# A change to a kernel

A Trainium2 kernel in Tile. Each change is traced through the code before it is run; then its result is given, and at the end why.

## The inputs

From the reference program:

~~~python
D_MODEL = 1024
BATCH = 1
SEQ = 2048
DEPTH = 2
GRID_W = 64
CTX_LEN = 256
EPS = 1e-6
ROPE_THETA = 10000.0
Q_BLOCK = 128
A_HEADS = 8
A_NOPE = 64
A_ROPE = 32
A_V = 64
A_QK = A_NOPE + A_ROPE
KV_LORA = 256
Q_LORA = 768
A_WIDTH = A_HEADS * A_V
B_HEADS = 4
B_DK = 64
B_DV = 128
B_KW = B_HEADS * B_DK
B_WIDTH = B_HEADS * B_DV
GATE_RANK = 16
GATE_TAU = 16.0
CHUNK = 64
C_HEADS = 16
C_HD = 64
C_WIDTH = C_HEADS * C_HD
WIN_ROWS = 8
WIN_COLS = 16
EVEN_SPLITS = (Q_LORA, KV_LORA, A_ROPE, A_WIDTH, B_KW, B_KW, B_WIDTH, 2 * GATE_RANK, B_WIDTH)
EVEN_IN = sum(EVEN_SPLITS)
ODD_IN = 4 * C_WIDTH
N_EVEN = (DEPTH + 1) // 2
N_ODD = DEPTH // 2
kernel_name = "hybrid_mla_gla_natten_prefix_dit"
_drawn_inputs = setup_inputs
def setup_inputs(seed: int = 0) -> dict:
    key = jax.random.key(seed)
    ks = jax.random.split(key, 23)
    D = D_MODEL
    def normal(i, shape, s=1.0):
        return s * jax.random.normal(ks[i], shape, jnp.float32)
    def gain(i, shape):
        return 1.0 + normal(i, shape, 0.05)
    return {
        "x": normal(0, (BATCH, SEQ, D)),
        "c": normal(1, (BATCH, D)),
        "ctx": normal(2, (BATCH, CTX_LEN, D)),
        "c_ctx": normal(3, (D,)),
        "norm_g": gain(4, (DEPTH, D)),
        "ada_w": normal(5, (DEPTH, D, 3 * D), 0.5 * D ** -0.5),
        "ada_b": normal(6, (DEPTH, 3 * D), 0.02),
        "ev_w_in": normal(7, (N_EVEN, D, EVEN_IN), D ** -0.5),
        "ev_q_norm": gain(8, (N_EVEN, Q_LORA)),
        "ev_w_uq": normal(9, (N_EVEN, Q_LORA, A_HEADS * A_QK), Q_LORA ** -0.5),
        "ev_kv_norm": gain(10, (N_EVEN, KV_LORA)),
        "ev_w_ukv": normal(11, (N_EVEN, KV_LORA, A_HEADS * (A_NOPE + A_V)), KV_LORA ** -0.5),
        "ev_q_gain": gain(12, (N_EVEN, A_QK)),
        "ev_k_gain": gain(13, (N_EVEN, A_QK)),
        "ev_gate_w": normal(14, (N_EVEN, 2, GATE_RANK, B_KW), GATE_RANK ** -0.5),
        "ev_gate_b": normal(15, (N_EVEN, 2, B_KW), 0.1),
        "ev_gla_norm": gain(16, (N_EVEN, B_WIDTH)),
        "ev_w_out": normal(17, (N_EVEN, A_WIDTH + B_WIDTH, D), (A_WIDTH + B_WIDTH) ** -0.5),
        "od_w_in": normal(18, (N_ODD, D, ODD_IN), D ** -0.5),
        "od_q_gain": gain(19, (N_ODD, C_HD)),
        "od_k_gain": gain(20, (N_ODD, C_HD)),
        "od_rpb": normal(21, (N_ODD, C_HEADS, 2 * WIN_ROWS - 1, 2 * WIN_COLS - 1), 0.1),
        "od_w_out": normal(22, (N_ODD, C_WIDTH, D), C_WIDTH ** -0.5),
    }
def setup_inputs(seed=0):
    import zlib
    import numpy as np
    out = dict(_drawn_inputs(seed))
    spreads = {}
    factors = {'ctx': 3.381,
     'norm_g': 4.144,
     'ada_b': 3.806,
     'ev_q_norm': 8.0,
     'ev_w_uq': 6.519,
     'ev_kv_norm': 8.0,
     'ev_q_gain': 8.0,
     'ev_k_gain': 8.0,
     'ev_gate_b': 8.0,
     'ev_gla_norm': 7.983,
     'od_q_gain': 8.0,
     'od_k_gain': 8.0,
     'od_rpb': 8.0}
    for name, (base, spread) in spreads.items():
        noise = np.random.default_rng([zlib.crc32(name.encode()), seed]).standard_normal(out[name].shape)
        drawn = base * np.exp(spread * noise) if base else spread * noise
        out[name] = jnp.asarray(drawn.astype(out[name].dtype))
    for name, factor in factors.items():
        out[name] = (out[name] * factor).astype(out[name].dtype)
    return out
~~~

## The kernel

This version passes the check below. Parts that the changes do not touch are left out, as marked.

~~~python
import numpy as np
from contextlib import ExitStack
import concourse.bacc as _bacc
import concourse.bass as bass
import concourse.tile as tile
from concourse import mybir
from concourse.bass_utils import run_bass_kernel_spmd
from concourse.masks import make_identity
F32 = mybir.dt.float32
F32R = mybir.dt.float32r
AF = mybir.ActivationFunctionType
ALU = mybir.AluOpType
AX = mybir.AxisListType
PSUM = bass.MemoryType.PSUM
P = 128
D = 1024
KD = D // P
SEQ = 2048
CTX = 256
T = SEQ + CTX
NT = T // P
NCT = CTX // P
# ... lines 23 to 37 left out
    n, w, _ = AXES[ax]
# ... lines 39 to 55 left out
def pieces(kind, ax, g, a, n):
    blocks, u = BLOCKS[kind][ax], AXES[ax][2]
    out = []
    for p in range(n):
# ... lines 60 to 62 left out
        else:
            out.append([p, i, 1])
    return out
Q_TABLE = [(g, c, *rect("q", g, c)[0], *rect("q", g, c)[1]) for g in (0, 1, 3) for c in (0, 1, 3)]
class Kern:
    HALF = slice(0, 512), slice(512, D)
    def __init__(self, tc, nc, ins, scr):
# ... lines 70 to 75 stand in the diff
        return es.enter_context(self.tc.tile_pool(name=name, bufs=bufs, space=space, **kw))
    def tl(self, pool, shape, tag, dt=F32, bufs=None):
        self.n += 1
        kw = {} if bufs is None else {"bufs": bufs}
        return pool.tile(shape, dt, tag=tag, name=f"{tag}_{self.n}", **kw)
    def act(self, out, in_, func=AF.Copy, **kw):
        return self.nc.scalar.activation(out, in_, func, **kw)
    def load(self, out, in_):
        with self.tc.issue_after(self.chain.ins) if self.chain else ExitStack():
            self.chain = self.nc.sync.dma_start(out, in_)
        return self.chain
    def mm3(self, out, lhs, rhs, ks, start=True, stop=True):
        lh, ll = lhs
# ... lines 89 to 94 left out
    def mm3_steps(self, out, lhs, rhs, ks, start=True, stop=True):
        lh, ll = lhs
        rh, rl = rhs
        n = len(ks)
        for j, k in enumerate(ks):
            self.nc.tensor.matmul(out, lh(k), rh(k), start=start and j == 0, stop=False)
            self.nc.tensor.matmul(out, lh(k), rl(k), start=False, stop=False)
            yield self.nc.tensor.matmul(out, ll(k), rh(k), start=False, stop=stop and j == n - 1)
    def weave(self, main, side, ratio, lag, head=0):
        due, done, over = -float(head * ratio), [], 0.0
        while True:
            with ExitStack() as es:
                n = len(done) - lag - 1 + int(over)
                if n >= 0:
                    es.enter_context(self.tc.issue_after(done[min(n, len(done) - 1)].ins))
                if next(main, self) is self:
                    break
            self.pump()
            due += ratio
            while due >= 1:
                due -= 1
                r = next(side, None)
                if r is None:
                    over += 1
                else:
                    done.append(r)
        for _ in side:
            pass
    def held(self, steps):
        while True:
            with self.tc.issue_after(self.evicted.ins):
                if next(steps, self) is self:
                    return
            yield
# ... lines 129 to 134 left out
    def turn(self, n):
        while n and self.later:
            if next(self.later[0], self) is self:
                self.later.pop(0)
            else:
                n -= 1
    def drain(self):
        while self.ahead:
            for _ in self.ahead.pop(0):
                pass
    @staticmethod
    def cells(tiles, js, keep=lambda t, j: True, head=2, tail=2):
        n = len(tiles)
        groups = [tiles[:head]] + [[t] for t in tiles[head : n - tail]] + [tiles[n - tail :]]
        return [(t, j) for g in groups for j in js for t in g if keep(t, j)]
    def stream(self, cells, hT, cell, prep, done=None):
        last = {}
        for n, (t, j) in enumerate(cells):
            last["t", t] = last["j", j] = n
        tiles = list(dict.fromkeys(t for t, _ in cells))
        for t in tiles[: self.hbufs]:
            if t not in hT:
                hT[t] = prep(t)
        for n, (t, j) in enumerate(cells):
            yield from cell(t, j)
            if last["j", j] == n and done:
                done(j)
            if last["t", t] == n:
                i = tiles.index(t) + self.hbufs
                if i < len(tiles) and tiles[i] not in hT:
                    del hT[t]
                    hT[tiles[i]] = prep(tiles[i])
# ... lines 167 to 171 left out
    def consts(self, es):
# ... lines 173 to 175 left out
        self.ident = self.tl(cp, [P, P], "ident")
# ... lines 177 to 189 left out
        self.act(th[:], cond[:], AF.Tanh, scale=0.5)
        nc.vector.scalar_tensor_tensor(out=th[:], in0=th[:], scalar=1.0, in1=cond[:], op0=ALU.add, op1=ALU.mult)
        nc.vector.tensor_scalar(out=self.condT[:], in0=th[:], scalar1=0.5, scalar2=None, op0=ALU.mult)
        self.pick = self.tl(cp, [P, 2, 2], "pick")
        nc.gpsimd.memset(self.pick[:], 0.0)
        for c in range(2):
            nc.gpsimd.memset(self.pick[:, c, c : c + 1], 1.0)
# ... lines 197 to 202 stand in the diff
        nc.sync.dma_start(bias[:], self.i["ada_bc"])
        wide = self.tl(sp, [P, KD, 64], "cond64", bufs=1)
        nc.gpsimd.memset(wide[:], 0.0)
        nc.vector.tensor_copy(wide[:, :, :2], self.condT[:])
        sel = self.tl(sp, [P, 2], "adasel", bufs=1)
        nc.vector.tensor_tensor(out=sel[:], in0=self.ident[:, :2], in1=self.ident[:, 64:66], op=ALU.add)
        for n, b in enumerate((0, 2, 1, 3)):
            ps = self.tl(pp, [P, 512], tags[0], bufs=2)
            for hf in range(2):
                w = self.tl(sp, [P, 4, 512], "adaw", bufs=8)
                nc.sync.dma_start(w[:], self.i["ada_w"][0, :, b, hf * 4 : hf * 4 + 4, :])
                for k in range(4):
                    r = slice((k % 2) * 64, (k % 2) * 64 + 64)
                    nc.tensor.matmul(ps[r, :], wide[:, hf * 4 + k, :], w[:, k, :], start=hf == 0 and k < 2, stop=hf == 1 and k > 1)
            row = self.tl(sp, [P, 512], "adarow", bufs=2)
            self.act(row[:], ps[:])
            pt = self.tl(pp, [P, 512], tags[1], bufs=2)
# ... lines 220 to 249 left out
    def ada_row(self, l, b, ps, sp, pp, tag):
# ... lines 251 to 253 left out
        row = br
        nc.vector.tensor_tensor(out=row[:], in0=ps[:2, :], in1=br[:], op=ALU.add)
        if b < 4:
            pt = self.tl(pp, [P, 512], tag, bufs=2)
# ... lines 258 to 270 left out
    def prep_pool(self, es, name, side, bufs, wbufs):
        self.prp = self.pool(es, name, bufs=2, side=side, reuse_waits="tile")
        self.hbufs, self.wbufs = bufs, wbufs
    def prep(self, l, t, src, pp, tag, last=None, xp=None):
        parts = None if l else self.parts()
        return self.modulate(l, t, *self.transposed(t, src, pp, tag, xp, parts), last)
    def parts(self):
        return [self.tl(self.prp, [P, KD, P], "h" + z, F32R, bufs=self.hbufs) for z in ("hi", "lo")]
    def transposed(self, t, src, pp, tag, xp, parts):
        nc, sp = self.nc, self.prp
# ... lines 281 to 284 left out
        ps = [self.tl(pp, [P, 4, P], tag[0], bufs=tag[1]) for _ in range(2)]
        if parts:
            self.act(parts[1][:].rearrange("p k t -> p (k t)"), x[:], AF.Square, accum_out=ss[:, 0:1])
            self.rpow(ss[:, 1:2], ss[:, 0:1], 1.0 / D, EPS)
            nc.vector.tensor_scalar(out=x[:], in0=x[:], scalar1=ss[:, 1:2], scalar2=None, op0=ALU.mult)
        else:
            for g in range(2):
                self.act(ps[g][:].rearrange("p k t -> p (k t)"), x[:, self.HALF[g]], AF.Square, accum_out=ss[:, g : g + 1])
            nc.gpsimd.tensor_scalar(out=ss[:, 1:2], in0=ss[:, 0:1], scalar1=ss[:, 1:2], scalar2=EPS * D, op0=ALU.add, op1=ALU.add)
            nc.gpsimd.tensor_tensor(out=ss[:, 1:2], in0=ss[:, 1:2], in1=self.mhalf[:, :1], op=ALU.pow)
            nc.vector.tensor_scalar(out=x[:], in0=x[:], scalar1=ss[:, 1:2], scalar2=D ** 0.5, op0=ALU.mult, op1=ALU.mult)
        for k in range(KD):
            nc.tensor.transpose(ps[k // 4][:, k % 4, :], x[:, k * P : k * P + P], self.ident[:])
# ... lines 298 to 304 stand in the diff
        h = x[:].rearrange("p (k t) -> p k t", k=KD)
        for g in range(2):
            s = slice(g * 4, g * 4 + 4)
            half = ps[g][:] if last else h[:, s, :]
            for k in range(4):
                b = g * 4 + k
# ... lines 311 to 320 stand in the diff
        nc, sp = self.nc, self.prp
        if (l, t) == (1, NT - 1):
            parts = self.parts()
            for n, y in enumerate(parts):
                nc.sync.dma_start(y[:].rearrange("p k t -> p (k t)").bitcast(F32), self.HL[n])
            return parts
        x = self.tl(sp, [P, D], "x", bufs=1)
        nc.sync.dma_start(x[:], self.H[l, t])
        h = x[:].rearrange("p (k t) -> p k t", k=KD)
        hi = self.tl(sp, [P, KD, P], "hhi", F32R, bufs=self.hbufs)
        lo = self.tl(sp, [P, KD, P], "hlo", F32R, bufs=self.hbufs)
        self.act(hi[:], h)
        nc.vector.tensor_tensor(out=lo[:], in0=h, in1=hi[:], op=ALU.subtract)
        return hi, lo
    def split_w(self, *a, **kw):
        d = {}
        for _ in self.split_steps(d, 0, *a, **kw):
            pass
        return d[0]
    def split_steps(self, dst, key, wp, src, K, cols, tag, step, rows=None, stage=None, place=None, after=None):
        nc = self.nc
        sp, bufs, width = stage or (self.prp, self.wbufs, cols)
        if place is None:
            place = [self.tl(wp, [P, K, cols], tag + z, F32R, bufs=1) for z in "hl"]
        hi, lo = dst[key] = place
# ... lines 346 to 362 left out
    def even_latent(self, ws, wrest, kept):
# ... lines 364 to 369 left out
        with ExitStack() as es:
            pp = self.pool(es, "epA", bufs=2, space=PSUM, reuse_waits="tile")
            px = ("px", 2)
            hT, lat, nat, win = {}, {}, {}, {}
            with ExitStack() as es2:
                st = self.pool(es2, "adaS", side="left", reuse_waits="tile")
# ... lines 376 to 502 left out
            def fin(t):
                qn, kn = nat.pop(t)
                for z, (src, da, dc) in enumerate(((qn, self.QA, self.QC), (kn, self.KA, self.KC))):
                    col = 2 * z + (0 if t < NCT else 1)
                    for h2 in range(2):
# ... lines 508 to 519 left out
                        hs, ts = slice(h2 * 4, h2 * 4 + 4), slice(t * P, t * P + P)
# ... lines 521 to 527 left out
            ada = self.ada_steps([(0, 4), (0, 5)] + [(1, b) for b in range(6)], sp, pp, "tp")
            def first(t, j):
# ... lines 530 to 536 left out
            ahead = (_ for j in (2, 3, 4) for _ in self.rest_steps(wrest, j, ws, f"W{j - 2}"))
            for s in range(NT + 2):
# ... lines 539 to 548 left out
                for f, d in ((up, 1), (fin, 2)):
                    if s >= NT - 1:
                        for _ in zip(range(3), ahead):
                            pass
                        if f == fin and s >= NT:
                            first(NT - 1, s - NT + 2)
                            first(NT - 2, s - NT + 2)
                    if 0 <= s - d < NT:
                        f(s - d)
    REST = [512, 512, 352, 352, 352]
    def rest_steps(self, dst, j, wp, tag):
# ... lines 560 to 565 stand in the diff
        self.x1 = self.scr("x1", (T, D), F32)
        with ExitStack() as es:
            wp = self.pool(es, "ewB", side="left", reuse_waits="tile")
# ... lines 569 to 574 stand in the diff
                w = self.REST[j]
                ps = self.tl(pp, [P, 512], "gm")
                yield from self.mm3_steps(ps[:, :w], (lambda k: hi[:, k, :], lambda k: lo[:, k, :]),
                                          (lambda k: wh[:, k, :], lambda k: wl[:, k, :]), range(KD))
                u = self.tl(sp, [P, 512], "u", bufs=4)
                if j < 2:
                    self.evicted = self.last_tanh = self.act(u[:], ps[:], AF.Tanh, scale=0.5)
                    nc.vector.scalar_tensor_tensor(out=u[:], in0=u[:], scalar=1.0, in1=ps[:], op0=ALU.add, op1=ALU.mult)
                else:
                    self.evicted = self.act(u[:, :w], ps[:, :w])
                if j == 0:
                    pt = self.tl(pp, [P, 4, P], "tp", bufs=1)
# ... lines 587 to 591 left out
                elif j == 1:
                    st = nc.gpsimd.dma_start(self.Un[t, :, 1056:], u[:])
# ... lines 594 to 597 left out
            cells = self.cells(list(range(NT))[::-1], (2, 3, 4, 0, 1), lambda t, j: j not in (2, 3) or t < NT - 2)
            gemms = self.stream(cells, hT, cell, lambda t: self.reload(0, t))
            def maxes():
                for h in range(A_HEADS):
# ... lines 602 to 606 left out
                    for t in range(NT):
# ... lines 608 to 612 left out
                        for n, k0 in enumerate(range(0, lim, 512)):
                            w = min(512, lim - k0)
                            ps = self.tl(pp, [P, 512], "mx", bufs=5)
# ... lines 616 to 620 left out
                    ps = self.tl(pp, [P, 512], "mx", bufs=5)
                    mm = nc.tensor.transpose(ps[:NT, :P], mc[:], self.ident[:])
                    r = self.tl(sp, [P, P], "mr", F32R, bufs=1)
                    self.act(r[:NT], ps[:NT, :P], AF.Copy, scale=-1.0)
# ... lines 625 to 630 stand in the diff
    def gla(self, gp, gs, g1, gd, pp, tag, spare):
        nc = self.nc
        g = nc.gpsimd
        H = 4
        self.gQ = self.scr("gQ", (NT, P, 512), F32)
        self.gO = self.scr("gO", (NT, P, 512), F32)
        raw = self.tl(gs, [P, 512], "ge")
        nc.sync.dma_start(raw[:97], self.i["gate_w"])
        nc.sync.dma_start(raw[97:98], self.i["gate_w"][96:97])
# ... lines 640 to 652 left out
        bank = lambda: self.tl(pp, [P, 512], tag, bufs=2)
        z4 = lambda a: a.rearrange("p (h z d) -> p h z d", z=2, h=H)
        low, us, logs, tiles, turned, scores, rows = {}, {}, {}, {}, {}, {}, {}
        def fetch(c):
            if c >= NT:
                return
            u = self.tl(gs, [P, 32], "glr")
            nc.sync.dma_start(u[:], self.Un[c, :, 1024:1056])
            u3 = low[c] = self.tl(gs, [P, 3, 32], "gu3")
            g.tensor_copy(u3[:], u[:].unsqueeze(1).to_broadcast([P, 3, 32]))
# ... lines 663 to 715 left out
        def turn(c):
            qt, kt = tiles[c][2:]
            qT = self.tl(gs, [P, H, P], "gqT")
            kT = self.tl(g1, [P, H, P], "gkT", bufs=1)
            for dst, src, sc in ((qT, qt, 0.125), (kT, kt, 1.0)):
                ps = bank()
                for h in range(H):
                    self.woven = nc.tensor.transpose(ps[:, h * P : h * P + P], src[:, h * P : h * P + P], self.ident[:])
                self.act(dst[:].rearrange("p h t -> p (h t)"), ps[:], AF.Copy, scale=sc)
            nc.sync.dma_start(self.gQ[c], qT[:].rearrange("p h t -> p (h t)"))
            turned[c] = qT, kT
# ... lines 727 to 865 left out
    def finish(self, av, dacc, zt, dst, w, ap, pp, tag, lnp=None, bufs=(1, 2), out=None):
# ... lines 867 to 883 left out
    def even_attention(self, ap, pp, side):
# ... lines 885 to 887 left out
        W = TT * P
# ... lines 889 to 893 left out
        K, L, V = {}, {}, {}
        dma = lambda out, in_: nc.sync.dma_start(out.bitcast(F32), in_)
        def parts(j, p):
            return ((0, W // 2), (W // 2, W)) if j + p == 0 else ((0, W),)
# ... lines 898 to 919 left out
        def load(*gens):
            for g in gens:
                for _ in g:
                    pass
# ... lines 924 to 935 left out
        pend, late, O, sums = [], [], {}, {}
# ... lines 937 to 953 left out
        def place(kinds, mm, *marks):
            nonlocal want
            if want not in kinds:
                return mm
            self.woven = mm
            with ExitStack() as es:
                for x in (mm, *marks):
                    es.enter_context(self.tc.issue_after(x.ins))
                want = next(side, None)
            return self.woven
# ... lines 964 to 992 left out
        early, mm, added = {}, None, None
        for j in range(4):
# ... lines 995 to 1007 left out
            for nb, (q0, w, kts) in enumerate(blocks):
                if nb in early:
                    Q = early.pop(nb)
# ... lines 1011 to 1051 left out
        for _ in side:
# ... lines 1053 to 1057 left out
    def even_mix(self, e1, win, hT):
        nc = self.nc
        self.RT = self.scr("RT", (KD, P, T), F32)
        with ExitStack() as es:
# ... lines 1062 to 1070 left out
                def unit(place=None):
                    u = len(w)
                    if raw:
                        if u < 2:
                            x = self.tl(g1, [P, 1024], "gu", F32R)
                            place = x[:, :512], x[:, 512:1024]
                        elif u < 13:
                            place = [self.tl(q, [P, 512], t, F32R, bufs=1)[:] for q, t in places[2 * u - 4 : 2 * u - 2]]
                        else:
                            place = [self.tl(pre["ld"], [P, 512], "wo" + z, F32R)[:] for z in "hl"]
                        self.split_unit(w, u, raw.pop(), place)
                        u += 1
                    if u < 2 * KD - 1:
                        raw.append(self.load_unit(u, self.tl(g1, [P, 512], "gG", bufs=2)))
# ... lines 1085 to 1109 left out
            ws = [self.pool(e1, "owS", side="left", reuse_waits="tile")]
# ... lines 1111 to 1113 left out
        ws.append(self.pool(e1, "owT", side="left", reuse_waits="tile"))
# ... lines 1115 to 1120 left out
        hi, lo = place
# ... lines 1122 to 1132 left out
    def project_steps(self, hi, lo, x, g, w, bank, y, dst, ks=range(KD), split=KD):
        nc = self.nc
        ps, runs = {}, [(n, 0, split) for n in range(2)] + [(n, split, KD) for n in range(2)] if split < KD else [(n, 0, KD) for n in range(2)]
# ... lines 1136 to 1151 left out
    H4 = KD // 2
    def weight_sums(self, a, b, t1, t2, t3):
        dif = lambda o, x, y: self.nc.vector.tensor_tensor(out=o, in0=x, in1=y, op=ALU.subtract)
# ... lines 1155 to 1165 left out
        lo, hi = slice(0, self.H4), slice(self.H4, KD)
        tt = lambda o, x, y, op: self.nc.vector.tensor_tensor(out=o, in0=x, in1=y, op=op)
# ... lines 1168 to 1191 left out
        self.done = result(W, s1, 0, 0)
        yield
        prod(U, part(h["B"], 0), w["T3"], False)
        self.done = result(U, s5, 1, 1)
        yield
        prod(V, h["S4"], w["B22"], False)
        self.done = result(V, u2, 0, 1)
        yield
        prod(U, part(h["B"], 1), w["T4"], False)
        self.done = result(U, None, 1, 0)
# ... lines 1202 to 1211 left out
    def even_output(self, w, sp, pp, pre, win, hT, ws):
        nc, h4, ld, prp = self.nc, self.H4, pre["ld"], self.prp
# ... lines 1214 to 1218 left out
        bank = lambda: self.tl(pp, [P, 512], "pj", bufs=4)
        parts = lambda: [self.tl(sp, [P, KD, P], "pr" + c, F32R)[:] for c in "hl"]
        plain = lambda k0, n: [[x[:, 0, :] for x in w[k, n]] for k in range(k0, k0 + h4)]
# ... lines 1222 to 1236 left out
        late, sums = [], weights7()
# ... lines 1238 to 1248 left out
        for _ in sums:
# ... lines 1250 to 1261 left out
        def result(t):
            def f(ps, x, row, n):
                x, done = self.pair_result(ps, x, gates[0][:, self.HALF[n]], y)
# ... lines 1265 to 1267 left out
        ops, self.mm = pair(PLAIN), None
# ... lines 1269 to 1273 left out
        ahead = self.od_steps(win, 2, ws, lambda: self.done)
        for t in range(PLAIN, NT - 2, 2):
            end = t + 4 == NT
            if not end:
                ops = pair(t + 2)
# ... lines 1279 to 1291 left out
        for _ in ahead:
            pass
        ahead = self.od_steps(win, 3, ws, lambda: self.done)
# ... lines 1295 to 1308 left out
    def od_steps(self, dst, j, ws, after=None):
        n = self.OD_PLACE[j]
        return self.split_steps(dst, j, ws[n // 2], self.i["w_od"][:, j], KD, 512, f"w{n}", 1, after=after)
    def odd_qk(self, ws, win, hT):
        nc = self.nc
        self.V1c = self.scr("V1c", (2, P, NCT, 512), F32)
        self.V1 = self.scr("V1", (2, SEQ, 512), F32)
        self.Q1 = self.scr("Q1", (2, 8, P, SEQ), F32)
        self.K1 = self.scr("K1", (8, P, T), F32)
        self.K1t = self.scr("K1t", (2, 8, P, T), F32)
        with ExitStack() as es:
# ... lines 1320 to 1324 left out
            self.later += [self.od_steps(win, j, ws, lambda: self.done) for j in (0, 1)]
            pend, kt = [], {}
# ... lines 1327 to 1333 stand in the diff
                steps = self.mm3_steps(ps[:], (lambda k: hi[:, k, :], lambda k: lo[:, k, :]),
                                       (lambda k: wh[:, k, :], lambda k: wl[:, k, :]), range(KD))
                for n, _ in enumerate(steps):
                    if n == 5 and pend and (len(pend) > 1 or j == 4):
                        fin(*pend.pop(0))
                    yield
                if j == 4:
                    n = self.tl(sp, [P, 512], "onat", bufs=3)
                    self.done = self.act(n[:], ps[:].rearrange("p h d -> p (h d)"))
                    self.store_v(t, 0, n)
                    self.turn(3)
# ... lines 1345 to 1355 left out
            def fin(t, j, n):
# ... lines 1357 to 1376 left out
                g, r0 = divmod(2 * (t - NCT), 8)
# ... lines 1378 to 1380 left out
                for r in range(2):
                    oh, ol = (x[:].rearrange("p i (c b r) -> p i r c b", c=4, r=8)[:, :, r0 + r] for x in kt[j])
                    self.act(oh, view(ps, 2)[:, :, r], AF.Copy, scale=qkg[:, z : z + 1])
                    nc.vector.scalar_tensor_tensor(out=ol, in0=view(ps, 2)[:, :, r], scalar=qkg[:, z : z + 1],
                                                   in1=view(hi, 2)[:, :, r], op0=ALU.mult, op1=ALU.subtract)
                if r0 == 6:
                    store_k(kt.pop(j), j0, CTX + g * 512, 512)
# ... lines 1388 to 1395 stand in the diff
                pass
# ... lines 1397 to 1402 stand in the diff
        if t < NCT:
            self.nc.gpsimd.dma_start(self.V1c[f, :, t, :], v[:])
            return
        g, a = divmod(2 * (t - NCT), 8)
        for r in range(2):
            self.nc.gpsimd.dma_start(self.V1[f].rearrange("(q a) d -> a q d", a=8)[a + r, g * 64 : g * 64 + 64, :], v[r * 64 : r * 64 + 64])
    def odd_vz(self, ws, win, hT):
# ... lines 1410 to 1449 stand in the diff
                    nc.vector.memset(z[64 - i * 64 : 128 - i * 64].bitcast(F32), 0.0)
            def row(h, mc):
                pt = self.tl(pp, [P, 512], "mx", bufs=5)
                nc.tensor.transpose(pt[:16, :P], mc[:], self.ident[:])
                r = self.tl(mp, [P, P], "mr", F32R, bufs=1)
                self.act(r[:16], pt[:16, :P], AF.Copy, scale=-1.0)
# ... lines 1456 to 1458 left out
            tabs, kind = {}, (0, 1, 1, 3)
            def table(h, g):
# ... lines 1461 to 1466 stand in the diff
                    with self.tc.issue_after(self.wload.ins):
# ... lines 1468 to 1485 stand in the diff
                        if c % 2 == 1:
                            nc.vector.tensor_reduce(out=m[:, R - 1 : R + 1, 0], in_=pc[:], axis=AX.X, op=ALU.max)
                        (r0, nr), (c0, w) = rect("q", g, c)
                        ps = self.tl(pp, [P, 512], "mx", bufs=5)
                        a, n, d = even(c0, w)
# ... lines 1491 to 1513 stand in the diff
        NR, NC = (len(b) for b in BLOCKS["k"])
        with ExitStack() as es:
            self.ln_exp(self.last_tanh, es)
            gp, rp, fp, ep, mp, pad, *sets, lp = pools
            pp = self.pool(es, "oaPS", bufs=2, space=PSUM, reuse_waits="tile")
            units = [("l", n, 0) for n in range(16)]
            for n, at in enumerate((0, 3, 8, 14)):
                units[at:at] = [("c", n, u) for u in range(2)]
            both = lambda: self.tl(pp, [P, 2, 512], "st", bufs=2)
            halves = []
            def bank():
                if not halves:
                    ps = both()
                    halves.extend([ps[:, 0], ps[:, 1]])
                return halves.pop(0)
# ... lines 1529 to 1540 left out
            def part(name, j):
                src, n, w = {"q": (self.Q1, j, SEQ), "k": (self.K1t, j, T)}[name]
# ... lines 1543 to 1549 left out
            def values(j):
                V = self.tl(sets[j % 2], [P, NT, P], "ov", bufs=1)
# ... lines 1552 to 1555 left out
            def table(j):
                tab = self.tl(sets[j % 2], [P, 2, NR, NC], "tab", bufs=1)
                self.load(tab[:], self.i["rpb_k"][2 * j : 2 * j + 2].rearrange("i p (r c) -> p i r c", r=NR))
                return tab
# ... lines 1560 to 1566 left out
            def sums(acc, bb, n=1):
# ... lines 1568 to 1647 left out
            def split():
                for k in range(KD):
                    for n in range(2):
                        hi, lo = wout[k, n]
                        self.project_split(raw[k][:, n * 512 : n * 512 + 512], hi, lo)
                        wout[k, n] = [x.unsqueeze(1) for x in (hi, lo)]
                        yield
# ... lines 1655 to 1778 left out
            def parts(t, r):
                hi, lo = two((t + 1) % 2)
                self.project_split(r[:], hi, lo)
                return hi, lo
# ... lines 1783 to 1879 left out
    def build(self, es, out):
        self.out = out
        self.consts(es)
        with ExitStack() as e0:
            self.prep_pool(e0, "prp0", "right", 2, 2)
            ws = self.pool(e0, "ewS", side="left", reuse_waits="tile")
# ... lines 1886 to 1909 left out
    row = np.zeros((2, 32), np.float32)
# ... lines 1911 to 1913 left out
        row[z] = g[64:]
# ... lines 1915 to 1924 left out
    parts = [r[:, :, :512], r[:, :, 1568:], r[:, :, 512:864], r[:, :, 864:1216], r[:, :, 1216:1568]]
# ... lines 1926 to 1942 left out
    for kind in "kq":
        off, bad = [], []
        for ax, (_, w, u) in enumerate(AXES):
# ... lines 1946 to 1967 left out
    ins = {k: nc.dram_tensor(k, v.shape, mybir.dt.from_np(v.dtype), kind="ExternalInput").ap() for k, v in arrays.items()}
    out = nc.dram_tensor("out_0_dram", (1, SEQ, D), F32, kind="ExternalOutput").ap()
    with tile.TileContext(nc, schedule_with_timeline_sim=True) as tc:
        scr = lambda name, shape, dt: nc.dram_tensor(name, shape, dt, kind="Internal").ap()
# ... lines 1972 to 1975 left out
~~~

## The check

Each version is built for the chip and then run in the instruction-level simulator with its race detector on. The run must end, and the outputs must be finite and agree with the reference within bounds. A version can fail by a data race, a semaphore race, a deadlock, NaN or inf, wrong values, a read of memory that it has not written, or a refusal by the build. The simulator fills memory that was never written with NaN and refuses most reads of bytes that still belong to an earlier tile. Tile gives a tile its slot at its first write; tiles of one tag take their slots in the order in which the code first writes them, while other ready work may be reordered; a deadlock over slots is found when the kernel is built. The race detector takes semaphore waits and drains, with what follows from them, as order. Queue order serves between TensorE's matmuls and transposes, except in the row-tile case below; on another engine it does not order a compute instruction's write after an earlier compute instruction's read, whatever the distance. It also counts as data races, when nothing orders them, two engines on one PSUM bank and 32-partition quadrant, reads included; two matmuls from different row tiles of one tiling mode into one bank and quadrant; and two Pool instructions in which different Q7 cores both read or both write the same 16 partitions, the cores being counted from each operand's start partition. A wait on an engine's compute instruction covers its earlier compute instructions. Most reads of SBUF or PSUM bytes last written under another tensor's name are refused, padding included.

## Change 1, to the kernel above

~~~diff
--- before.py
+++ after.py
@@ -70,6 +70,7 @@
         self.tc, self.nc, self.i, self.scr = tc, nc, ins, scr
         self.n = 0
         self.ahead, self.later, self.calls, self.chain = [], [], 0, None
+        self.pw = {}
     def pool(self, es, name, bufs=1, space=None, **kw):
         if space is None:
             return es.enter_context(self.tc.tile_pool(name=name, bufs=bufs, **kw))
@@ -197,6 +198,7 @@
         self.gates = self.scr("gates", (2, 2, D), F32)
         self.H = self.scr("H", (2, NT, P, D), F32)
         self.HL = self.scr("HL", (2, P, D), F32)
+        self.Tw = self.scr("Tw", (7, P, 2, self.H4, 512), F32)
     def ada_first(self, sp, pp, tags):
         nc = self.nc
         bias = self.tl(sp, [P, 2, KD], "adabc", bufs=1)
@@ -298,7 +300,7 @@
         return x, ps, parts
     def modulate(self, l, t, x, ps, parts, last=None):
         nc = self.nc
-        hi, lo = last or parts or self.parts()
+        hi, lo = (last and last[:2]) or parts or self.parts()
         if last:
             lo = self.tl(self.prp, [P, D], "x", F32R, bufs=1)[:].rearrange("p (k t) -> p k t", k=KD)
         c = 1 if t < NCT else 0
@@ -311,10 +313,14 @@
                 self.act(half[:, k, :], ps[g][:, k, :], AF.Identity, scale=self.modA[l][:, b, c : c + 1], bias=self.modB[l][:, b, c : c + 1])
             nc.vector.tensor_copy(hi[:, s, :], half)
             nc.vector.tensor_tensor(out=lo[:, s, :], in0=half, in1=hi[:, s, :], op=ALU.subtract)
+            if last:
+                y = last[2]()
+                self.act(y[:].rearrange("p (k t) -> p k t", k=4), half)
+                nc.scalar.dma_start(self.H[l, t, :, self.HALF[g]], y[:])
         if last:
             for n, y in enumerate((hi, lo)):
                 nc.scalar.dma_start(self.HL[n], y.rearrange("p k t -> p (k t)").bitcast(F32))
-        elif l == 0 or t < NT - 3:
+        else:
             nc.scalar.dma_start(self.H[l, t], x[:])
         return hi, lo
     def reload(self, l, t):
@@ -560,6 +566,41 @@
         o, w = sum(self.REST[:j]), self.REST[j]
         src = self.i["w_rest"][:, KD * o : KD * (o + w)].rearrange("p (k c) -> p k c", k=KD)
         return self.split_steps(dst, j, wp, src, KD, w, tag, 2)
+    def sum_steps(self, sp):
+        nc, g = self.nc, self.nc.gpsimd
+        dif = lambda o, x, y: g.tensor_tensor(out=o[:], in0=x[:], in1=y[:], op=ALU.subtract)
+        for k in range(self.H4):
+            for c in (slice(0, 256), slice(256, 512)):
+                def load(name, n, kk):
+                    x = self.tl(sp, [P, 256], "ts" + name, bufs=1)
+                    nc.sync.dma_start(x[:], self.i["w_od"][:, 6 + n, kk, c])
+                    return x
+                def split(n, x):
+                    y = self.tl(sp, [P, 2, 256], "tsp", F32R, bufs=2)
+                    self.act(y[:, 0, :], x[:])
+                    dif(y[:, 1:2, :].rearrange("p z c -> p (z c)"), x, y[:, 0:1, :].rearrange("p z c -> p (z c)"))
+                    g.dma_start(self.Tw[n, :, :, k, c], y[:].bitcast(F32))
+                u0, u1, v1 = load("a", 0, k), load("b", 1, k), load("c", 1, k + self.H4)
+                yield
+                split(0, u0)
+                yield
+                dif(u0, u1, u0)
+                yield
+                split(1, u0)
+                yield
+                dif(u1, v1, u1)
+                split(5, v1)
+                yield
+                split(4, u1)
+                dif(v1, v1, u0)
+                v0 = load("a", 0, k + self.H4)
+                yield
+                split(2, v1)
+                yield
+                split(3, v0)
+                dif(v0, v0, v1)
+                yield
+                split(6, v0)
     def even_rest(self, ws, win, hT):
         nc = self.nc
         self.zaT = self.scr("zaT", (4, P, T), F32)
@@ -569,6 +610,7 @@
             sp = self.pool(es, "esB", bufs=2, side="left", reuse_waits="tile")
             pp = self.pool(es, "epB", bufs=2, space=PSUM, reuse_waits="tile")
             self.ahead += [self.held(self.rest_steps(win, 0, ws, "WU")), self.held(self.rest_steps(win, 1, wp, "wr1"))]
+            self.ahead.append(self.held(self.sum_steps(sp)))
             def cell(t, j):
                 hi, lo = hT[t]
                 wh, wl = win[j]
@@ -625,6 +667,7 @@
                     nc.gpsimd.dma_start(self.QM[h].rearrange("(t p) -> t p", p=P), r[:NT].bitcast(F32))
                     yield mm
             self.weave(gemms, maxes(), 1.06, 30, 20)
+            self.drain()
     @staticmethod
     def back_order():
         return list(range(NCT - 1, -1, -1)) + list(range(NT - 1, NCT - 1, -1))
@@ -1327,7 +1370,7 @@
             prep = lambda t, last=None: self.prep(1, t, self.x1, pp, ("px", 2), last, (sp, "hx") if t == 2 else None)
             def cell(t, j):
                 if (t, j) == (NT - 3, 3):
-                    hT[NT - 1] = prep(NT - 1, [self.tl(sp, [P, KD, P], "hx", F32R, bufs=1)[:], None])
+                    hT[NT - 1] = prep(NT - 1, [self.tl(sp, [P, KD, P], "hx", F32R, bufs=1)[:], None, lambda: self.tl(sp, [P, 512], "onat", bufs=3)])
                 hi, lo = hT[t]
                 wh, wl = win[j]
                 ps = self.tl(pp, [P, 8, 64], "gm", bufs=3)
@@ -1388,8 +1431,9 @@
             def store_k(parts, j0, o, w):
                 for u, x in enumerate(parts):
                     nc.gpsimd.dma_start(self.K1t[u, j0 : j0 + 4, :, o : o + w].rearrange("j p t -> p j t"), x[:].bitcast(F32))
-            nxt = {2: 4, 3: 5, 0: 6, 1: 7}
-            done = lambda j: j in nxt and self.later.append(self.od_steps(win, nxt[j], ws, lambda: self.done))
+            nxt = {2: lambda: self.od_steps(win, 4, ws, lambda: self.done), 3: lambda: self.od_steps(win, 5, ws, lambda: self.done),
+                   0: lambda: self.gate_weights((0, 1), ws), 1: lambda: self.gate_weights((2, 3), ws)}
+            done = lambda j: j in nxt and self.later.append(nxt[j]())
             cells = self.cells(list(range(NT - 3)), (2, 3, 0, 1), lambda t, j: j > 1 or t >= NCT, 1, 0)
             cells += [(t, j) for t in range(NT - 3, NT) for j in (2, 3)] + [(t, j) for j in (0, 1, 4) for t in range(NT - 3, NT)]
             for _ in self.stream(cells, hT, cell, prep, done):
@@ -1397,6 +1441,13 @@
             del hT[NT - 1]
             while pend:
                 fin(*pend.pop(0))
+    PARTS = ["w2h", "w2l", "w3h", "w3l", "w0h", "w1h", "w1l"]
+    def gate_weights(self, parts, ws):
+        for i in parts:
+            x = self.pw[i] = self.tl(ws[int(self.PARTS[i][1]) // 2], [P, 2, self.H4, 512], self.PARTS[i], F32R, bufs=1)
+            self.wload = self.nc.sync.dma_start(x[:].bitcast(F32), self.Tw[i])
+            for _ in range(6):
+                yield
     def by_tile(self, out, in_):
         self.act(out.rearrange("d (c r b) -> d r c b", c=4, r=8), in_.rearrange("d (r c b) -> d r c b", r=8, c=4))
     def store_v(self, t, f, v):
@@ -1410,40 +1461,151 @@
         nc = self.nc
         self.z1 = self.scr("z1", (KD, P, SEQ), F32)
         self.M1 = self.scr("M1", (16, SEQ), F32)
-        place, width = {}, {0: 0, 1: 0, 3: 0}
+        spot, width = {}, {0: 0, 1: 0, 3: 0}
         for g, c, _, nr, _, nk in Q_TABLE:
-            place[g, c] = width[g]
+            spot[g, c] = width[g]
             width[g] += nr * nk
         start = {0: 0, 1: width[0], 3: width[0] + width[1]}
         with ExitStack() as es:
             sp = self.pool(es, "osB", bufs=2, side="left", reuse_waits="tile")
             mp = self.pool(es, "omB", bufs=2, side="left", reuse_waits="tile")
             pp = self.pool(es, "opB", bufs=2, space=PSUM, reuse_waits="tile")
+            again, used, units = 100, [0], list(range(NCT, NT, 2))
+            spots, filled = [], [0]
+            sums = self.tl(sp, [P, 512], "zs", bufs=1)[:]
+            def place():
+                if not spots:
+                    return self.tl(sp, [P, 512], "ovz", bufs=3)[:]
+                filled[0] += 1
+                return spots[filled[0] % 4]
+            def bank():
+                used[0] += 1
+                return self.tl(pp, [P, 512], f"sv{used[0] % 3}", bufs=1)[:]
             def cell(t, j):
                 hi, lo = hT[t]
                 wh, wl = win[j]
-                ps = self.tl(pp, [P, 512], "gm")
-                yield from self.mm3_steps(ps[:], (lambda k: hi[:, k, :], lambda k: lo[:, k, :]),
+                ps = bank()
+                yield from self.mm3_steps(ps, (lambda k: hi[:, k, :], lambda k: lo[:, k, :]),
                                           (lambda k: wh[:, k, :], lambda k: wl[:, k, :]), range(KD))
-                n = self.tl(sp, [P, 512], "ovz", bufs=3)
-                if j < 6:
-                    self.done = self.act(n[:], ps[:])
-                    self.store_v(t, j - 4, n)
-                    self.turn(3)
+                t %= again
+                n = place()
+                self.done = self.act(n, ps)
+                self.store_v(t, j - 4, n)
+                if j == 5 and t >= NCT:
+                    o = (t - NCT) * P
+                    nc.scalar.dma_start(self.out[o : o + P, :], self.x1[CTX + o : CTX + o + P, :])
+                self.turn(3)
+            ops, raw, due = [], {}, []
+            def fetch(n, name):
+                if n < len(units):
+                    row, z = {"a": 0, "b": 1}[name[0]], int(name[1])
+                    src = self.H[1, units[n] + row].rearrange("p (z c) -> z p c", z=2)[z]
+                    nc.sync.dma_start(raw[name][n % len(raw[name])], src)
+            def operand(n, i):
+                for x in due:
+                    fetch(*x)
+                due.clear()
+                if n >= len(units):
                     return
-                self.done = self.last_tanh = self.act(n[:], ps[:], AF.Tanh, scale=0.5)
-                self.turn(3)
-                nc.vector.scalar_tensor_tensor(out=n[:], in0=n[:], scalar=1.0, in1=ps[:], op0=ALU.add, op1=ALU.mult)
-                pt = self.tl(pp, [P, 4, P], "tp", bufs=1)
+                r = {name: places[n % len(places)] for name, places in raw.items()}
+                tt = lambda o, x, y, op: nc.gpsimd.tensor_tensor(out=o, in0=x, in1=y, op=op)
+                if i == 1:
+                    tt(r["s"], r["b0"], r["b1"], ALU.add)
+                elif i == 2:
+                    tt(r["s"], r["s"], r["a0"], ALU.subtract)
+                elif i == 4:
+                    tt(r["b0"], r["a0"], r["b0"], ALU.subtract)
+                elif i == 5:
+                    tt(r["a1"], r["a1"], r["s"], ALU.subtract)
+                x = r[("a0", "s", "s", "a1", "b0", "a1", "b1")[i]].rearrange("p (k t) -> p k t", k=self.H4)
+                hi, lo = ops[i]
+                self.act(hi, x)
+                tt(lo, x, hi, ALU.subtract)
+                due.extend((n + len(raw[name]), name) for name in {4: ("a0", "b0"), 5: ("a1",), 6: ("b1",)}.get(i, ()))
+            def first_operands():
+                x = self.tl(ws[0], [P, 4, 2, self.H4, P], "w0l", F32R, bufs=1)
+                ops.extend([x[:, i, z] for z in range(2)] for i in range(4))
+                for name in ("a0", "b0", "b1"):
+                    raw[name] = [self.tl(self.prp, [P, 512], "wraw", bufs=3)[:]]
+                raw["a1"] = [self.tl(mp, [P, 512], "mraw", bufs=1)[:]]
+                raw["s"] = [sums]
+                for name in ("a0", "b0", "b1", "a1"):
+                    fetch(0, name)
+                    yield
+                for _ in range(4):
+                    yield
                 for i in range(4):
-                    nc.tensor.transpose(pt[:, i, :], n[:, i * P : i * P + P], self.ident[:])
-                z = self.tl(sp, [P, 4, P], "ozt", bufs=1)
-                self.act(z[:], pt[:])
-                o = (t - NCT) * P
-                st = nc.scalar.dma_start(self.z1[(j - 6) * 4 : (j - 6) * 4 + 4, :, o : o + P].rearrange("j p t -> p j t"), z[:])
-                if j == 7:
-                    with self.tc.issue_after(st.ins):
-                        nc.scalar.dma_start(self.out[o : o + P, :], self.x1[CTX + o : CTX + o + P, :])
+                    operand(0, i)
+                    for _ in range(3):
+                        yield
+            def last_operands():
+                for tag in ("hhi", "hlo", "hhi"):
+                    x = self.tl(self.prp, [P, 2, self.H4, P], tag, F32R, bufs=2)
+                    ops.append([x[:, z] for z in range(2)])
+                for i in range(4, 7):
+                    operand(0, i)
+                x = self.tl(self.prp, [P, 2, 512], "x", bufs=1)
+                raw["b1"].append(x[:, 1])
+                spots.extend([*(place() for _ in range(3)), x[:, 0]])
+                due.clear()
+                fetch(1, "b1")
+                fetch(2, "b1")
+            def done(j):
+                if j == 4:
+                    self.later.append(self.gate_weights((4,), ws))
+                    self.later.append(first_operands())
+                else:
+                    self.turn(100)
+                    for _ in self.gate_weights((5, 6), ws):
+                        pass
+                    last_operands()
+            turned, zt = [], []
+            def gate(t, c, ps, x):
+                if x is not None:
+                    nc.vector.tensor_tensor(out=x, in0=ps, in1=x, op=ALU.add)
+                y, n = ps if x is None else x, zt[len(turned) % 2]
+                self.done = self.last_tanh = self.act(n, y, AF.Tanh, scale=0.5)
+                nc.vector.scalar_tensor_tensor(out=n, in0=n, scalar=1.0, in1=y, op0=ALU.add, op1=ALU.mult)
+                turned.append((t, c, n, place() if x is None else x))
+            def flip():
+                for m, (t, c, n, z) in enumerate(turned):
+                    if n is None:
+                        continue
+                    pt = self.tl(pp, [P, 4, P], "mx", bufs=5)
+                    for i in range(4):
+                        nc.tensor.transpose(pt[:, i, :], n[:, i * P : i * P + P], self.ident[:])
+                    z = z.rearrange("p (i t) -> p i t", i=4)
+                    self.act(z, pt[:])
+                    o = (t - NCT) * P
+                    nc.scalar.dma_start(self.z1[c * 4 : c * 4 + 4, :, o : o + P].rearrange("j p t -> p j t"), z)
+                    turned[m] = t, c, None, None
+            def unit(n):
+                banks, kept = [bank() for _ in range(3)], {}
+                used[0] -= 2
+                for i, m in enumerate((0, 1, 0, 2, 0, 1, 0)):
+                    ps, w, op = banks[m], self.pw[i], ops[i]
+                    for k in range(self.H4):
+                        for e, (x, y) in enumerate(((0, 0), (0, 1), (1, 0))):
+                            mm = nc.tensor.matmul(ps, op[x][:, k, :], w[:, y, k, :], start=i in (0, 1, 3) and k == 0 and e == 0,
+                                                  stop=k == self.H4 - 1 and e == 2, skip_group_check=True)
+                        yield mm
+                    if i < 3:
+                        kept[(3, 4, 5)[i]] = x = place()
+                        self.done = self.act(x, ps)
+                    else:
+                        row, c = {3: (0, 0), 4: (1, 1), 5: (0, 1), 6: (1, 0)}[i]
+                        gate(units[n] + row, c, ps, kept.pop(i, None))
+                    operand(n + 1, i)
+            def gemms(plain):
+                yield from plain
+                x = self.tl(self.prp, [P, 2, 512], "hlo", bufs=2)
+                zt.extend(x[:, n] for n in range(2))
+                for n in range(len(units)):
+                    for step, mm in enumerate(unit(n)):
+                        if step % 4 == 3:
+                            flip()
+                        yield mm
+                flip()
             zq = [[self.tl(mp, [P, 512], f"mz{i}{a}", F32R, bufs=1) for a in range(2)] for i in range(2)]
             for i in range(2):
                 for z in zq[i]:
@@ -1461,6 +1623,17 @@
                 if h < 16:
                     tabs[g] = self.tl(mp, [P, width[g]], f"mtab{g}", bufs=1)
                     nc.sync.dma_start(tabs[g][:], self.i["rpb_q"][h, :, start[g] : start[g] + width[g]])
+            asked = {}
+            def ask(n):
+                if n < 64:
+                    h, g = divmod(n, 4)
+                    b = h % 2 * 64
+                    q = asked[n] = self.tl(mp, [P, 512], "mq", F32R, bufs=2)
+                    nc.sync.dma_start(q[b : b + 64].bitcast(F32), self.Q1[0, h // 2, b : b + 64, g * 512 : g * 512 + 512])
+            def turn_q(n):
+                if n < 64:
+                    b = n // 4 % 2 * 64
+                    self.by_tile(zq[n // 4 % 2][n % 2][b : b + 64], asked.pop(n)[b : b + 64])
             def maxes():
                 for h in range(16):
                     j, b = h // 2, (h % 2) * 64
@@ -1468,18 +1641,20 @@
                         if b == 0:
                             k = self.tl(mp, [P, T], "mk", F32R, bufs=2)
                             nc.sync.dma_start(k[:].bitcast(F32), self.K1[j])
-                        for g in ((0, 1, 3) if h == 0 else (3,)):
-                            table(h, g)
+                        if h == 0:
+                            for g in (0, 1, 3):
+                                table(h, g)
+                            ask(0)
+                            ask(1)
+                            turn_q(0)
                     m = self.tl(mp, [P, 16, 2], "mm")
                     kl = k[:, CTX:].rearrange("d (r c) -> d r c", r=32)
                     for R in range(16):
                         g, c = divmod(R, 4)
                         if c == 0:
-                            q = self.tl(mp, [P, 512], "mq", F32R, bufs=1)
-                            nc.sync.dma_start(q[b : b + 64].bitcast(F32), self.Q1[0, j, b : b + 64, g * 512 : g * 512 + 512])
-                            zt = zq[h % 2][g % 2]
-                            self.by_tile(zt[b : b + 64], q[b : b + 64])
-                        lh = zt[:, c * P : c * P + P]
+                            ask(4 * h + g + 2)
+                            turn_q(4 * h + g + 1)
+                        lh = zq[h % 2][g % 2][:, c * P : c * P + P]
                         if c % 2 == 0:
                             pc = self.tl(pp, [P, 2, CTX], "mx", bufs=5)
                         nc.tensor.matmul(pc[:, c % 2, :], lh, k[:, :CTX], start=True, stop=True)
@@ -1491,23 +1666,26 @@
                         ps = ps[:, : nr * n].rearrange("p (r c) -> p r c", r=nr)
                         mm = nc.tensor.matmul(ps, lh, kl[:, r0 : r0 + nr, a : a + n], start=True, stop=True)
                         ps = ps[:, :, d : d + w]
-                        o = place[kind[g], kind[c]]
+                        o = spot[kind[g], kind[c]]
                         tb = tabs[kind[g]][:, o : o + nr * w].rearrange("p (r c) -> p r c", r=nr)
                         nc.vector.tensor_tensor_reduce(out=ps, in0=ps, in1=tb, scale=1.0, scalar=-3e38, op0=ALU.add, op1=ALU.max,
                                                        accum_out=m[:, R, 1:2])
                         yield mm
-                        if R in (5, 13):
-                            table(h + 1, R // 8)
+                        if R in (8, 15):
+                            table(h + 1, R // 15)
+                        elif R == 3 and h:
+                            table(h, 3)
                         if R == 5 and h:
                             row(*turn)
                     mc = self.tl(mp, [P, 16], "mc", bufs=1)
                     nc.vector.tensor_reduce(out=mc[:], in_=m[:], axis=AX.X, op=ALU.max)
                     turn = (h, mc)
                 row(*turn)
-            first = [NT - 3, NT - 2, NT - 1]
-            cells = self.cells(first + list(range(NT - 3))[::-1], (4, 5, 6, 7), lambda t, j: (j > 4 or t < NT - 3) and (j < 6 or t >= NCT))
-            gemms = self.stream(cells, hT, cell, lambda t: self.reload(1, t))
-            self.weave(gemms, maxes(), 0.615, 15, 32)
+            last = 6
+            cells = [(t, 5) for t in range(NT - 3, NT)] + [(t, j) for t in range(NT - 4, last - 1, -1) for j in (4, 5)]
+            cells += [(t, 4) for t in range(last - 1, -1, -1)] + [(1, 5), (0, 5)] + [(again + t, 5) for t in range(2, last)]
+            plain = self.stream(cells, hT, cell, lambda t: self.reload(1, t % again), done)
+            self.weave(gemms(plain), maxes(), 0.65, 15, 32)
     def odd_attention(self, out, pools, left, wout):
         nc = self.nc
         self.RT1 = self.scr("RT1", (KD, P, SEQ), F32)
~~~

### Trace

1. Hunks in order.
- `__init__`: `self.pw` dict.
- `consts`: DRAM scratch `Tw` (7,128,2,4,512).
- `modulate`: `last` grows to three items. A PSUM half is copied to an `onat` tile and stored to `H[l,t]`, and the `H` store becomes unconditional otherwise.
- `sum_steps`: tags `tsa/tsb/tsc` (1 KiB each) and `tsp` (2 x 2 KiB) in `esB`. Pool subtracts, writes `Tw`.
- `even_rest`: appends it to `ahead`; `drain()` at the end.
- `odd_qk`: `nxt` calls `gate_weights` for j 0 and 1.
- `gate_weights`: fills the seven tags of `PARTS` from `Tw`.
- `odd_vz`: PSUM `gm`, `tp` give way to `sv0..2`. Gates become seven products per tile pair, with operands in `w0l`, `hhi`, `hlo`. `mq` and table prefetch are re-timed.

2. Algebra of the weights. Call W6 top B11, W7 top B12, W6 bottom B21, W7 bottom B22. `split(0,u0)` gives B11. `dif(u0,u1,u0)` gives T1=B12-B11, part 1. `split(5,v1)` gives B22. `dif(u1,v1,u1)` gives T3=B22-B12, part 4. `dif(v1,v1,u0)` gives T2=B22-T1, part 2. `v0` is B21, part 3, and `dif(v0,v0,v1)` gives B21-T2, part 6. Does `v0` in tag `tsa`, bufs=1, overwrite a live `u0`? The last read of `u0` is `dif(v1,v1,u0)`, the line before that load, so the slot wait points backwards.

3. Algebra of the operands. With row 0 as a and row 1 as b: i=1 sets s=b0+b1, i=2 s-a0, i=4 b0=a0-b0, i=5 a1-s. The list `("a0","s","s","a1","b0","a1","b1")` gives A11, S1, S2, A12, S3, S4, A22, matched with parts B11, T1, T2, B21, T3, B22, -T4.
Banks (0,1,0,2,0,1,0): bank0=P1, kept for i=3; bank1=P5, kept for i=4; bank0+=P6 is U2, kept for i=5.
i=3: P2+P1 = row 0 col 0. i=4: U2+P7+P5 = row 1 col 1. i=5: P5+P3+U2 = row 0 col 1. i=6: U3-P4 = row 1 col 0. The map in `row, c` agrees with all four.

4. Accumulation bits. `start=i in (0, 1, 3) and k == 0 and e == 0` sets first_mm once per bank per unit. The Trainium skill's PSUM page says a matmul without it adds where the bit is set, and that a synchronised read in mid-group is allowed. The ScalarE copy reads bank0 between i=0 and i=2, and Tile serialises two engines on one tile's bank. Each `sv` tag has its own bank, so the three groups do not clear each other's bits.

5. Bank count and rotation: sv 3 + mx 5 = 8 banks, the old total of gm 2 + tp 1 + mx 5. `used[0] -= 2` makes the next unit's bank0 the present bank1 (free after i=5), its bank1 the present bank2 (free after i=3), its bank2 the present bank0, first needed at i=3. All waits are on earlier code.

6. Raw fetches. `operand(0,4)` makes due a0, b0 of unit 1, fetched at `operand(0,5)`. a1 is fetched at `operand(0,6)`. The due b1 is cleared, then `fetch(1,"b1")` goes to `x[:, 1]` and `fetch(2,"b1")` to the first place. `operand(1,6)` makes due b1 of unit 3, place 3%2=1, whose unit-1 reader has just been written. Is s overwritten early? `operand(n+1,1)` follows `operand(n,5)`, its last reader. At the end, n=8 returns after fetches guarded by `n < len(units)`.

7. Who writes `H[1]` rows 2 to 17 before these fetches? Tiles up to 16 go through the unconditional `else`, and 17 by the two `onat` halves. `half` is then the modulated PSUM half, and `y` views it as k=4 by t, the order `fetch` expects. `last[:2]` is a non-empty list, so `or` does not fall through.

8. `onat` has three slots. At the start of cell (15,3) can two pending tiles hold two of them? Yes: a pop occurs at step 5 when `len(pend)>1`. y of g=0 takes the third; y of g=1 waits for that DMA or for a pending tile's `fin`. `fin` needs neither y nor `hT[17]`, and cell (15,3) reads `hT[15]`. No cycle forms, though hidden lines 1345 to 1355 allocate some of these tiles.

9. Staging buffers. `place()` is called three times while `spots` is empty, as the list is built before `extend`. Each unit then takes four places (i=0,1,2,6) in a ring of four. The i=0 place is flipped before i=5 begins; the i=6 one is flipped at step 3 of the next unit, and its place returns only at that unit's i=6. `zt` alternates two halves, and `flip()` at `step % 4 == 3` runs before the following `gate`, so no untransposed half is replaced.

10. Tags reused. `w0l` is taken after j=4's last cell, `w1h/w1l` after j=5's; `w2`, `w3` after j=0 and j=1. `OD_PLACE` is left out; `ws[n // 2]` with four weight places fits these tags. Each is 2*4*512*4 = 16 KiB, as was [8,512]. `hhi` 2 and `hlo` 2 fill four 4 KiB slots, with `zt` as the second `hlo`. Old cell tiles have no later readers.

11. Cells: j=5 covers 15..17, 14..6, 1, 0 and 102..105, all 18 tiles; j=4 covers 14..0, while `odd_qk` does 15..17. `t %= again` restores indices and `reload(1, t % again)` the row. `win[5]` is wanted in the first cell, as in the old cell order.

12. `maxes`: `turn_q(n)` writes `zq[n // 4 % 2][n % 2]`, equal to `zq[h % 2][g % 2]` for n=4h+g. At g, n+2 is asked and n+1 turned, and two `mq` slots suffice. `table(h+1,0)` at R=8 follows kind 0's last use (R=3), `table(h+1,1)` at R=15 follows R=11, and `table(h,3)` at R=3 precedes R=12.

13. Operand legality. All new Pool operands (`ts*`, `tsp`, `wraw`, `mraw`, `zs`, the second `b1` place in `x`, ops) lie in SBUF and start at partition 0, so each core keeps its own partitions. `gate` gives VectorE one PSUM input. DMAs bitcast F32R to F32, so nothing casts on the sync or scalar queue.

14. Space: the odd phase grows by mraw 2, zs 2, mq 2, less ozt 2, about 4 KiB per partition; `esB` grows by 7. The totals cannot be formed from the printed lines.

15. Weighing: no printed line yields a fault. The riskiest new access is the fetch of `H[1]` row 17, closed by `nc.scalar.dma_start(self.H[l, t, :, self.HALF[g]], y[:])`, earlier in program order and tracked by Tile. Residual doubt sits in SBUF space and the hidden `pump`. The forecast is a pass.

Verdict before the run: it passes the check (chance of passing: 80 in 100).

### Result

The version passed the check. It also gave the right result on a Trainium2 chip.

## Why change 1 passed

A near version produced NaN or inf:

~~~text
NonfiniteError: H has 65536 nan elements, 100%
~~~

From that version to this one:

~~~diff
--- before.py
+++ after.py
@@ -301,5 +301,5 @@
     def modulate(self, l, t, x, ps, parts, last=None):
         nc = self.nc
-        hi, lo = last or parts or self.parts()
+        hi, lo = (last and last[:2]) or parts or self.parts()
         if last:
             lo = self.tl(self.prp, [P, D], "x", F32R, bufs=1)[:].rearrange("p (k t) -> p k t", k=KD)
@@ -314,8 +314,12 @@
             nc.vector.tensor_copy(hi[:, s, :], half)
             nc.vector.tensor_tensor(out=lo[:, s, :], in0=half, in1=hi[:, s, :], op=ALU.subtract)
+            if last:
+                y = last[2]()
+                self.act(y[:].rearrange("p (k t) -> p k t", k=4), half)
+                nc.scalar.dma_start(self.H[l, t, :, self.HALF[g]], y[:])
         if last:
             for n, y in enumerate((hi, lo)):
                 nc.scalar.dma_start(self.HL[n], y.rearrange("p k t -> p (k t)").bitcast(F32))
-        elif l == 0 or t < NT - 3:
+        else:
             nc.scalar.dma_start(self.H[l, t], x[:])
         return hi, lo
@@ -1367,5 +1371,5 @@
             def cell(t, j):
                 if (t, j) == (NT - 3, 3):
-                    hT[NT - 1] = prep(NT - 1, [self.tl(sp, [P, KD, P], "hx", F32R, bufs=1)[:], None])
+                    hT[NT - 1] = prep(NT - 1, [self.tl(sp, [P, KD, P], "hx", F32R, bufs=1)[:], None, lambda: self.tl(sp, [P, 512], "onat", bufs=3)])
                 hi, lo = hT[t]
                 wh, wl = win[j]
@@ -1468,5 +1472,11 @@
             pp = self.pool(es, "opB", bufs=2, space=PSUM, reuse_waits="tile")
             again, used, units = 100, [0], list(range(NCT, NT, 2))
-            place = lambda: self.tl(sp, [P, 512], "ovz", bufs=4)[:]
+            spots, filled = [], [0]
+            sums = self.tl(sp, [P, 512], "zs", bufs=1)[:]
+            def place():
+                if not spots:
+                    return self.tl(sp, [P, 512], "ovz", bufs=3)[:]
+                filled[0] += 1
+                return spots[filled[0] % 4]
             def bank():
                 used[0] += 1
@@ -1519,5 +1529,5 @@
                     raw[name] = [self.tl(self.prp, [P, 512], "wraw", bufs=3)[:]]
                 raw["a1"] = [self.tl(mp, [P, 512], "mraw", bufs=1)[:]]
-                raw["s"] = [place()]
+                raw["s"] = [sums]
                 for name in ("a0", "b0", "b1", "a1"):
                     fetch(0, name)
@@ -1536,10 +1546,9 @@
                     operand(0, i)
                 x = self.tl(self.prp, [P, 2, 512], "x", bufs=1)
-                raw["s"] = [x[:, 0]]
                 raw["b1"].append(x[:, 1])
-                for x in due:
-                    fetch(1, x[1])
+                spots.extend([*(place() for _ in range(3)), x[:, 0]])
                 due.clear()
                 fetch(1, "b1")
+                fetch(2, "b1")
             def done(j):
                 if j == 4:
~~~

The riskiest new access is `fetch`, which reads half rows of `self.H[1, units[n] + row]`. `units` runs 2, 4, ..., 16, so rows 2 to 17 are read. The old kernel stored layer-1 rows only under `elif l == 0 or t < NT - 3`, with NT = 18. Rows 15, 16 and 17 never reached `H[1]`, and nothing read them there: 15 and 16 stayed in `hT`, and 17 came back through `HL`.

The near version kept that condition while already having the new reads. Its message, `H has 65536 nan elements, 100%`, fits one `fetch`: 128 x 512 = 65536 elements, all unwritten DRAM. The message names no row. Likely the first is row 15, second half, the `b1` of `units[6]` = 14, which is queued first.

The passing version writes the missing rows. The bare `else:` stores 15 and 16. For row 17, whose modulated halves sit in PSUM, `last[2]()` supplies an `onat` tile, and `nc.scalar.dma_start(self.H[l, t, :, self.HALF[g]], y[:])` stores each half. The deciding rule comes from the check: unwritten memory is NaN, so every row fetched needs an earlier writer.

The differing `place`, `sums` and `spots` lines move buffers and do not bear on this message. Nor does the `fetch(2, "b1")` line, though it mends a second fault: the near version fetched the `b1` of unit 1 twice and that of unit 2 never.

The trace in hindsight. Step 7 decided it: it asked who writes `H[1]` rows 2 to 17 and named both the `else` store and the two `onat` halves, the stores that the near version lacked. Recounts hold: three `sv` banks plus five `mx` make 8; j=5 covers 3 + 9 + 2 + 4 = 18 tiles; each unit takes four places.

Steps 8, 10 and 14 rested on left-out lines: the `onat` users, `OD_PLACE` and the space totals. The pass settles that this build fits and finds no slot deadlock; the chip run gave the right result.

To carry over. When a change re-reads from DRAM scratch rows that an earlier version kept on chip, list the indices read and check them against the condition guarding each store of that scratch.
